# Reordering of the last two row tiles (turn, router logits, norm, store) around the sample top-k, and of the first expert's row gather

A Trainium2 kernel in raw Bass, reviewed for correctness before it was run.

## The reference

~~~python
import math
import jax, jax.numpy as jnp
from jax import lax
import numpy as np
D_MODEL = 1024
BATCH = 1
SEQ = 256
DEPTH = 1
DEC_BATCH = 1
DEC_SEQ = 512
PAST_LEN = 128
GLA_HEADS = 4
GLA_DK = 64
GLA_DV = 128
GLA_GATE_RANK = 16
GLA_TAU = 16.0
GLA_CHUNK = 64
DIFF_HEADS = 4
DIFF_DH = 64
DIFF_DV = 2 * DIFF_DH
Q_BLOCK = 128
ROPE_THETA = 10000.0
N_EXPERTS = 16
EC_FACTOR = 2
D_EXPERT = 2 * D_MODEL
RMS_EPS = 1e-6
GLA_QK = GLA_HEADS * GLA_DK
GLA_V = GLA_HEADS * GLA_DV
DIFF_QK = DIFF_HEADS * 2 * DIFF_DH
DIFF_V = DIFF_HEADS * DIFF_DV
MIX_WIDTH = GLA_V + DIFF_V
IN_SIZES = (GLA_QK, GLA_QK, GLA_V, GLA_V, GLA_GATE_RANK, GLA_GATE_RANK, DIFF_QK, DIFF_QK, DIFF_V)
IN_WIDTH = sum(IN_SIZES)
kernel_name = "hymba_gla_diffattn_ec_moe_encoder"
def rms_norm(x, gain):
    xf = x.astype(jnp.float32)
    y = xf * lax.rsqrt(jnp.mean(xf * xf, axis=-1, keepdims=True) + RMS_EPS)
    return y * gain.astype(jnp.float32)
def lambda_init(layer):
    return 0.8 - 0.6 * math.exp(-0.3 * layer)
def apply_rope(x):
    T, dh = x.shape[1], x.shape[-1]
    inv_freq = jnp.power(ROPE_THETA, -jnp.arange(0, dh, 2, dtype=jnp.float32) / dh)
    ang = jnp.arange(T, dtype=jnp.float32)[:, None] * inv_freq[None, :]
    cos = jnp.cos(ang)[None, :, None, None, :]
    sin = jnp.sin(ang)[None, :, None, None, :]
    x1, x2 = x[..., : dh // 2], x[..., dh // 2:]
    return jnp.concatenate([x1 * cos - x2 * sin, x2 * cos + x1 * sin], axis=-1)
def gla_chunked(q, k, v, log_a, strict):
    B, T, H, DK = q.shape
    DV = v.shape[-1]
    C = GLA_CHUNK
    N = T // C
    def blk(t):
        return t.reshape(B, N, C, H, t.shape[-1]).transpose(0, 3, 1, 2, 4).astype(jnp.float32)
    q, k, v, log_a = blk(q), blk(k), blk(v), blk(log_a)
    b = jnp.cumsum(log_a, axis=3)
    b_mid = b[:, :, :, C // 2 - 1: C // 2, :]
    b_last = b[:, :, :, C - 1: C, :]
    scores = jnp.einsum('bhncd,bhnsd->bhncs', q * jnp.exp(b - b_mid), k * jnp.exp(b_mid - b))
    idx = jnp.arange(C)
    mask = (idx[:, None] > idx[None, :]) if strict else (idx[:, None] >= idx[None, :])
    scores = jnp.where(mask, scores, 0.0)
    o_intra = jnp.einsum('bhncs,bhnse->bhnce', scores, v)
    u = jnp.einsum('bhncd,bhnce->nbhde', k * jnp.exp(b_last - b), v)
    decay = jnp.exp(b_last[:, :, :, 0, :]).transpose(2, 0, 1, 3)
    def step(s, inp):
        d, du = inp
        return d[..., None] * s + du, s
    s0 = jnp.zeros((B, H, DK, DV), jnp.float32)
    _, s_prev = lax.scan(step, s0, (decay, u))
    o_inter = jnp.einsum('bhncd,nbhde->bhnce', q * jnp.exp(b), s_prev)
    o = o_intra + o_inter
    return o.transpose(0, 2, 3, 1, 4).reshape(B, T, H, DV)
def gla_mixer(q, k, v, og, lr_f, lr_b, wg_f, bg_f, wg_b, bg_b, norm_g):
    B, T, _ = q.shape
    q = q.reshape(B, T, GLA_HEADS, GLA_DK).astype(jnp.float32) * (GLA_DK ** -0.5)
    k = k.reshape(B, T, GLA_HEADS, GLA_DK)
    v = v.reshape(B, T, GLA_HEADS, GLA_DV)
    z_f = (lr_f @ wg_f).astype(jnp.float32) + bg_f.astype(jnp.float32)
    z_b = (lr_b @ wg_b).astype(jnp.float32) + bg_b.astype(jnp.float32)
    la_f = (jax.nn.log_sigmoid(z_f) / GLA_TAU).reshape(B, T, GLA_HEADS, GLA_DK)
    la_b = (jax.nn.log_sigmoid(z_b) / GLA_TAU).reshape(B, T, GLA_HEADS, GLA_DK)
    o_f = gla_chunked(q, k, v, la_f, False)
    fl = lambda t: jnp.flip(t, axis=1)
    o_b = fl(gla_chunked(fl(q), fl(k), fl(v), fl(la_b), True))
    o = rms_norm(o_f + o_b, norm_g).reshape(B, T, GLA_V)
    return o * jax.nn.silu(og.astype(jnp.float32))
def diff_attention(q, k, v, qn_g, kn_g, lq1, lk1, lq2, lk2, norm_g, lam_init):
    B, T, _ = q.shape
    q = q.reshape(B, T, DIFF_HEADS, 2, DIFF_DH)
    k = k.reshape(B, T, DIFF_HEADS, 2, DIFF_DH)
    v = v.reshape(B, T, DIFF_HEADS, DIFF_DV).astype(jnp.float32)
    q = apply_rope(rms_norm(q, qn_g)) * (DIFF_DH ** -0.5)
    k = apply_rope(rms_norm(k, kn_g))
    f32 = jnp.float32
    lam = (jnp.exp(jnp.sum(lq1.astype(f32) * lk1.astype(f32)))
           - jnp.exp(jnp.sum(lq2.astype(f32) * lk2.astype(f32))) + lam_init)
    nb = T // Q_BLOCK
    qb = q.reshape(B, nb, Q_BLOCK, DIFF_HEADS, 2, DIFF_DH).transpose(1, 0, 2, 3, 4, 5)
    def block(qblk):
        s = jnp.einsum('bqhmd,bkhmd->bhmqk', qblk, k)
        p = jax.nn.softmax(s, axis=-1)
        w = p[:, :, 0] - lam * p[:, :, 1]
        return jnp.einsum('bhqk,bkhe->bqhe', w, v)
    o = lax.map(block, qb)
    o = o.transpose(1, 0, 2, 3, 4).reshape(B, T, DIFF_HEADS, DIFF_DV)
    o = rms_norm(o, norm_g) * (1.0 - lam_init)
    return o.reshape(B, T, DIFF_V)
def expert_choice_ffn(h, w_router, w_gate, w_up, w_down):
    B, T, D = h.shape
    n = B * T
    cap = max(1, EC_FACTOR * n // N_EXPERTS)
    xt = h.reshape(n, D)
    aff = jax.nn.softmax((xt @ w_router).astype(jnp.float32), axis=-1)
    gates, idx = lax.top_k(aff.T, cap)
    xe = xt[idx]
    a = jnp.einsum('ecd,edf->ecf', xe, w_gate)
    u = jnp.einsum('ecd,edf->ecf', xe, w_up)
    ye = jnp.einsum('ecf,efd->ecd', jax.nn.silu(a) * u, w_down).astype(jnp.float32)
    ye = ye * gates[..., None]
    out = jnp.zeros((n, D), jnp.float32).at[idx.reshape(-1)].add(ye.reshape(-1, D))
    return out.reshape(B, T, D)
def encoder_layer(x, layer, norm1_g, w_in, gla_wg_f, gla_bg_f, gla_wg_b, gla_bg_b, gla_norm_g,
                  qk_norm_q, qk_norm_k, lambda_q1, lambda_k1, lambda_q2, lambda_k2, diff_norm_g,
                  w_out, norm2_g, w_router, w_gate, w_up, w_down):
    dt = x.dtype
    h = rms_norm(x, norm1_g).astype(dt)
    proj = h @ w_in
    offs = [int(o) for o in np.cumsum(IN_SIZES)[:-1]]
    gq, gk, gv, gog, glr_f, glr_b, dq, dk, dv = jnp.split(proj, offs, axis=-1)
    a = gla_mixer(gq, gk, gv, gog, glr_f, glr_b, gla_wg_f, gla_bg_f, gla_wg_b, gla_bg_b, gla_norm_g)
    d = diff_attention(dq, dk, dv, qk_norm_q, qk_norm_k, lambda_q1, lambda_k1, lambda_q2,
                       lambda_k2, diff_norm_g, lambda_init(layer))
    mix = jnp.concatenate([a, d], axis=-1).astype(dt)
    x = x + (mix @ w_out).astype(dt)
    h2 = rms_norm(x, norm2_g).astype(dt)
    x = x + expert_choice_ffn(h2, w_router, w_gate, w_up, w_down).astype(dt)
    return x
def setup_inputs(seed: int = 0) -> dict:
    key = jax.random.key(seed)
    ks = jax.random.split(key, 24)
    f32 = jnp.float32
    nrm = lambda k, shape, scale: jax.random.normal(k, shape, f32) * scale
    gain = lambda k, n: 1.0 + 0.01 * jax.random.normal(k, (DEPTH, n), f32)
    return {
        "x_prompt": jax.random.normal(ks[0], (BATCH, SEQ, D_MODEL), f32),
        "x_sample": jax.random.normal(ks[1], (DEC_BATCH, DEC_SEQ, D_MODEL), f32),
        "norm1_g": gain(ks[2], D_MODEL),
        "w_in": nrm(ks[3], (DEPTH, D_MODEL, IN_WIDTH), D_MODEL ** -0.5),
        "gla_wg_f": nrm(ks[4], (DEPTH, GLA_GATE_RANK, GLA_QK), GLA_GATE_RANK ** -0.5),
        "gla_bg_f": nrm(ks[5], (DEPTH, GLA_QK), 0.1),
        "gla_wg_b": nrm(ks[6], (DEPTH, GLA_GATE_RANK, GLA_QK), GLA_GATE_RANK ** -0.5),
        "gla_bg_b": nrm(ks[7], (DEPTH, GLA_QK), 0.1),
        "gla_norm_g": gain(ks[8], GLA_DV),
        "qk_norm_q": gain(ks[9], DIFF_DH),
        "qk_norm_k": gain(ks[10], DIFF_DH),
        "lambda_q1": nrm(ks[11], (DEPTH, DIFF_DH), 0.1),
        "lambda_k1": nrm(ks[12], (DEPTH, DIFF_DH), 0.1),
        "lambda_q2": nrm(ks[13], (DEPTH, DIFF_DH), 0.1),
        "lambda_k2": nrm(ks[14], (DEPTH, DIFF_DH), 0.1),
        "diff_norm_g": gain(ks[15], DIFF_DV),
        "w_out": nrm(ks[16], (DEPTH, MIX_WIDTH, D_MODEL), MIX_WIDTH ** -0.5),
        "norm2_g": gain(ks[17], D_MODEL),
        "w_router": nrm(ks[18], (DEPTH, D_MODEL, N_EXPERTS), D_MODEL ** -0.5),
        "w_gate": nrm(ks[19], (DEPTH, N_EXPERTS, D_MODEL, D_EXPERT), D_MODEL ** -0.5),
        "w_up": nrm(ks[20], (DEPTH, N_EXPERTS, D_MODEL, D_EXPERT), D_MODEL ** -0.5),
        "w_down": nrm(ks[21], (DEPTH, N_EXPERTS, D_EXPERT, D_MODEL), D_EXPERT ** -0.5),
    }
def reference(x_prompt, x_sample, norm1_g, w_in, gla_wg_f, gla_bg_f, gla_wg_b, gla_bg_b,
              gla_norm_g, qk_norm_q, qk_norm_k, lambda_q1, lambda_k1, lambda_q2, lambda_k2,
              diff_norm_g, w_out, norm2_g, w_router, w_gate, w_up, w_down):
    y_prompt = x_prompt
    y_sample = x_sample
    for l in range(DEPTH):
        lw = (norm1_g[l], w_in[l], gla_wg_f[l], gla_bg_f[l], gla_wg_b[l], gla_bg_b[l],
              gla_norm_g[l], qk_norm_q[l], qk_norm_k[l], lambda_q1[l], lambda_k1[l],
              lambda_q2[l], lambda_k2[l], diff_norm_g[l], w_out[l], norm2_g[l],
              w_router[l], w_gate[l], w_up[l], w_down[l])
        y_prompt = encoder_layer(y_prompt, l, *lw)
        y_sample = encoder_layer(y_sample, l, *lw)
    return (y_prompt, y_sample)
_drawn_inputs = setup_inputs
def setup_inputs(seed=0):
    import zlib
    import numpy as np
    out = dict(_drawn_inputs(seed))
    spreads = {}
    factors = {'norm1_g': 3.751,
     'gla_bg_f': 3.957,
     'gla_bg_b': 3.818,
     'gla_norm_g': 28.106,
     'qk_norm_q': 5.307,
     'qk_norm_k': 6.133,
     'lambda_k2': 2.758,
     'diff_norm_g': 97.638,
     'norm2_g': 17.052}
    for name, (base, spread) in spreads.items():
        noise = np.random.default_rng([zlib.crc32(name.encode()), seed]).standard_normal(out[name].shape)
        drawn = base * np.exp(spread * noise) if base else spread * noise
        out[name] = __import__('jax').numpy.asarray(drawn.astype(out[name].dtype))
    for name, factor in factors.items():
        out[name] = (out[name] * factor).astype(out[name].dtype)
    return out
~~~

## The kernel before

This version passed the check below.

Parts that the change does not touch are left out, as marked.

~~~python
from contextlib import ExitStack
import numpy as np
import concourse.bass as bass
from concourse import mybir
from concourse.alu_op_type import AluOpType as ALU
ACT = mybir.ActivationFunctionType
F32 = mybir.dt.float32
F32R = mybir.dt.float32r
U32 = mybir.dt.uint32
AX_X = mybir.AxisListType.X
P = 128
D = 1024
KD = D // P
T_PROMPT, T_SAMPLE = 256, 512
TOK = T_PROMPT + T_SAMPLE
NT = TOK // P
GROUPS = ((0, 2), (2, 4))
HEADS = 4
DK, DV = 64, 128
RANK = 16
CHUNK = 64
NCH = TOK // CHUNK
SL = 512
C_QK, C_V, C_OG, C_LR = 0, 512, 1024, 1536
C_DQ, C_DK, C_DV = 1568, 2080, 2592
SLICES = (C_QK, C_V, C_DQ, C_OG, C_DK, C_DV)
FIRST = 2
BODY = 4 * NT
ORDER = (2, 3, 4, 5, 0, 1)
POS = {t: p for p, t in enumerate(ORDER)}
FILL = {1: [("unit", 0, 0)], 3: [("unit", 1, 0)],
# ... lines 32 to 37 left out
STEP = {x: i for i, xs in FILL.items() for x in xs}
HALF_LOWS = {8: (0,), 9: (1,), 10: (2,), 11: (3,), 12: (4,), 13: (5,), 14: (6,), 15: (7,)}
LAST_HALVES = ((0, 0), (0, 1), (1, 0), (1, 1))
LAST_BANK = {(0, 0): 4, (0, 1): 5, (1, 0): 6, (1, 1): 1}
EPS = 1e-6
TAU = 16.0
LAM_INIT = 0.2
NE = 16
FE = 2 * D
CAP_P, CAP_S = 2 * T_PROMPT // NE, 2 * T_SAMPLE // NE
CAP = CAP_P + CAP_S
FS = 512
NS = FE // FS
FC = FS // P
NQ = NE * NS
RAW = 8
CONV = 4
AHEAD = 3
TW = 2048
# ... lines 57 to 102 left out
def build(nc, a, y_prompt, y_sample, h2_prompt, h2_sample):
    ctx = ExitStack()
    with ctx:
        def sb(name, shape, dt=F32):
            return ctx.enter_context(nc.sbuf_tensor(name, shape, dt))
        def sem(name):
            return ctx.enter_context(nc.semaphore(name))
        ps = ctx.enter_context(nc.psum_tensor("ps", [P, 8, 512], F32))
# ... lines 111 to 130 left out
        Q = at("Q", 65536, [P, HEADS, TOK])
        K = at("K", 77824, [P, HEADS, TOK])
        V = at("V", 90112, [P, NT, SL])
        VD = at("VD", 77824, [P, NT, SL])
        QT = at("QT", 114688, [P, HEADS, TOK])
        KT = at("KT", 126976, [P, HEADS, TOK])
        OA = at("OA", 65536, [P, HEADS, NT, DV])
        OG = at("OG", 102400, [P, NT, SL])
        OD = at("OD", 90112, [P, NT, SL])
# ... lines 140 to 142 left out
        X = at("X", 139264, [P, NT, D])
# ... lines 144 to 189 left out
        XE = at("XE", 188416, [P, D])
        tabf = at("tabf", 208896, [P, 4 * CAP])
        GR = 96
# ... lines 193 to 246 left out
        s_rt2, s_hn2, s_tr2, s_h2a, s_h2d = (sem(n) for n in
            ("root2", "normed2", "h2_turned", "h2T_from_act", "h2T_from_dve"))
        s_h2w = [sem(f"h2_stored{b}") for b in range(2)]
        s_lg, s_lmx, s_lex, s_aff, s_afT, s_afc = (sem(n) for n in
            ("router_logits", "router_max", "router_exp", "affinity", "affinity_turned", "affinity_copied"))
        s_vals = sem("top_values_listed")
        s_top, s_topT, s_route = sem("top_ready"), sem("top_turned"), sem("routes_ready")
# ... lines 254 to 256 left out
        s_gat, s_xtp, s_xth, s_xtl = (sem(n) for n in
            ("rows_gathered", "rows_turned", "xT_high", "xT_low"))
        s_silu, s_hid, s_hT, s_gth, s_gtl = (sem(n) for n in
            ("silu_of_gate", "hidden_ready", "hidden_turned", "hiddenT_high", "hiddenT_low"))
# ... lines 261 to 265 left out
        UNITS = tile_plan()
        NCONST = 17
# ... lines 268 to 278 left out
        LR_COPIED = freed_count(unit_of("lr", 0, 1))
        n_free_a = sum(evacuated_by(k[0]) == "act" for k in UNITS)
        n_free_q = sum(evacuated_by(k[0]) == "scaled" for k in UNITS)
        TILES = weight_plan()
        NTI = len(TILES)
# ... lines 284 to 287 left out
        FILLED = [x for xs in FILL.values() for x in xs]
        HALVES = [x for x in FILLED if x[0] == "half"] + [("half", t, f) for t, f in LAST_HALVES]
        BANKS, EARLIER = [], []
        for u, (kind, s, t) in enumerate(UNITS):
            if u >= len(UNITS) - 2:
                b = 6 + u - (len(UNITS) - 2)
            elif kind == "rope" and t % NT < 2:
                b = 6 + t % 2
            else:
# ... lines 297 to 322 left out
        ATT = [(g, h, t) for g in (1, 0) for t in range(GROUPS[g][1]) for h in range(HEADS)]
        block = ctx.enter_context(nc.Block())
        @block.sync
        def _(sp):
# ... lines 327 to 400 left out
            def store_h2(t):
                p = POS[t]
                sp.wait_ge(s_hn2, p + 1)
                rows = h2_prompt[t * P:(t + 1) * P, :] if t < 2 else h2_sample[(t - 2) * P:(t - 1) * P, :]
                sp.dma_start(rows, hn[:, p % 2, :]).then_inc(s_h2w[p % 2], 16)
            for t in ORDER[:4]:
                store_rows(t)
# ... lines 408 to 419 left out
            for b in range(2):
                sp.wait_ge(s_h2w[b], 16 * (NT // 2))
        @block.gpsimd
        def _(pool):
# ... lines 424 to 433 left out
            def swap_halves(v):
# ... lines 435 to 438 left out
                B = tabs[:, 2 * s + 1, pos, :]
# ... lines 440 to 476 left out
                pool.indirect_dma_start(out=XE[CAP_S:CAP, :], out_offset=None, in_=h2_prompt,
                                        in_offset=bass.IndirectOffsetOnAxis(ap=pidx[0:CAP_P, e:e + 1], axis=0))\
                    .then_inc(s_gat, 16)
            def gather(e):
                pool.wait_ge(s_xtp, 2 * e)
                gather_sample(e)
                gather_prompt(e)
            def add_rows(e):
                if e >= 1:
                    pool.wait_ge(s_add, 32 * e)
                pool.wait_ge(s_y, 2 * (e + 1))
                if e == NE - 1:
                    pool.wait_ge(s_ylast, 2)
                pool.indirect_dma_start(out=y_sample[0],
                                        out_offset=bass.IndirectOffsetOnAxis(ap=sidx[0:CAP_S, e:e + 1], axis=0),
                                        in_=Ys[e % 2][0:CAP_S, :], in_offset=None, compute_op=ALU.add)\
                    .then_inc(s_add, 16)
                pool.indirect_dma_start(out=y_prompt[0],
                                        out_offset=bass.IndirectOffsetOnAxis(ap=pidx[0:CAP_P, e:e + 1], axis=0),
                                        in_=Yp[e % 2][0:CAP_P, :], in_offset=None, compute_op=ALU.add)\
                    .then_inc(s_add, 16)
            pool.wait_ge(s_clear, 2)
            pool.wait_ge(s_top, CAP_S // 8)
            pool.tensor_copy(valr[0:NE, :], topv[0:NE, :])
            pool.tensor_copy(valr[32:32 + NE, :], topv[32:32 + NE, ::-1]).then_inc(s_vals, 1)
            pool.wait_ge(s_vals, 1)
            pool.wait_ge(s_lg, NT)
            pool.memset(XTh[0][:, :, CAP:P].bitcast(F32), 0.0)
            pool.memset(XTl[0][:, :, CAP:P].bitcast(F32), 0.0)
            for j in range(2):
                pool.memset(gTh[j][:, :, CAP:P].bitcast(F32), 0.0)
                pool.memset(gTl[j][:, :, CAP:P].bitcast(F32), 0.0).then_inc(s_pad, 1)
            pool.wait_ge(s_route, 1)
            pool.wait_ge(s_h2w[0], 16 * 3)
            pool.wait_ge(s_h2w[1], 16 * 2)
            gather_sample(0)
            pool.wait_ge(s_h2w[1], 16 * 3)
            pool.memset(XTh[1][:, :, CAP:P].bitcast(F32), 0.0)
            pool.memset(XTl[1][:, :, CAP:P].bitcast(F32), 0.0).then_inc(s_pad, 1)
            pool.wait_ge(s_route, 2)
            gather_prompt(0)
            pool.memset(nlam[:, 1:2], 0.0).then_inc(s_issued, 1)
            gather(1)
            pool.wait_ge(s_out, 16 * NT)
            pool.wait_ge(s_tables, 1)
            for e in range(NE):
                if e + 2 < NE:
                    gather(e + 2)
                add_rows(e)
        @block.tensor
        def _(pe):
            def bank(b):
                return ps[:, b, :]
            def turn_norm(t):
                pe.wait_ge(s_hn1, t + 1)
                if t >= 2:
                    pe.wait_ge(s_ht_d, 2 * (t - 1))
                for k in range(KD):
                    mm = pe.transpose(ps[:, 4 + 2 * (t % 2) + k // 4, (k % 4) * P:(k % 4 + 1) * P],
                                      hn[:, t % 2, k * P:(k + 1) * P], ident[:])
                    if k % 4 == 3:
                        mm.then_inc(s_tr1, 1)
            def three(out, lh, ll, rh, rl, k, first=0, last=KD - 1):
                pe.matmul(out, lh, rh, start=(k == first), stop=False)
                pe.matmul(out, ll, rh, start=False, stop=False)
                return pe.matmul(out, lh, rl, start=False, stop=(k == last))
            def slice_ready(n, k):
                pe.wait_ge(s_wih, KD * n + k + 1)
                pe.wait_ge(s_wil, KD * n + k + 1)
            def unit(kind, s, t):
# ... lines 547 to 550 left out
                if kind == "qk":
                    t0, n = GROUPS[t]
                    pe.wait_ge(s_ht_d, 2 * (t0 + n))
                    for k in range(KD):
                        if s == 0 and t == 0:
                            slice_ready(0, k)
                        mm = three(ps[:, b, 0:n * P].rearrange("p (t c) -> p t c", t=n),
                                   wih[:, k, s * P:(s + 1) * P], slice_low[0][:, k, s * P:(s + 1) * P],
                                   HTh[:, k, t0 * P:(t0 + n) * P].rearrange("p (t c) -> p t c", t=n),
                                   HTl[:, t0:t0 + n, k, :], k)
                elif kind == "lr":
                    if t == 0:
                        pe.wait_ge(s_lrh, 1)
# ... lines 564 to 566 left out
                    for k in range(KD):
# ... lines 568 to 571 left out
                        if k == 0:
                            pe.matmul(both[0:2 * RANK], wlrh[:, k, :], HTl[:, t0:t0 + n, k, :], start=False, stop=False)
                elif kind == "gate":
                    t0, n = GROUPS[t]
                    if s == 0 and t == 0:
                        pe.wait_ge(s_wg, 64)
                        pe.wait_ge(*LR_COPIED)
                    mm = pe.matmul(ps[:, b, 0:n * P], wg[:, s, :], lrT[:, t0 * P:(t0 + n) * P],
                                   start=True, stop=True)
                elif kind == "rope":
                    pe.wait_ge(s_rope, t + 1)
                    for h in range(HEADS):
# ... lines 584 to 591 left out
            def scores(h, g):
                t0, n = GROUPS[g]
                if g == 0:
# ... lines 595 to 597 left out
                    if h % 2:
                        pe.wait_ge(*freed_count(unit_of("rope", 0, roped_at((h - 1) * NT + 4)[-1])))
                elif h >= 1:
                    pe.wait_ge(s_oc, 2 * h)
                for t in range(n):
# ... lines 603 to 687 left out
            def fill(x):
# ... lines 689 to 693 left out
                if kind == "unit":
                    unit("tok", len(SLICES) - 1, t)
                elif kind == "turn":
                    pe.wait_ge(s_mixa, POS[t] + 1)
                    for k in range(4):
                        mm = pe.transpose(ps[:, bank_, k * P:(k + 1) * P], OA[:, k, t, :], ident[:])
                    mm.then_inc(s_mta_a, 1)
                elif kind == "dturn":
                    diff_turned(t)
                elif kind == "dhalf":
                    diff_half(t, f)
                else:
                    gla_half(t, f, bank_, 3)
            def gla_half(t, f, bank_, last):
                pe.wait_ge(s_mla, POS[t] + 1)
                for k in range(4):
                    pe.wait_ge(s_woh, KD * f + k + 1)
                    pe.wait_ge(s_wol, KD * f + k + 1)
                    mm = three(ps[:, bank_, :], MTh[:, k, t * P:(t + 1) * P], MTl[:, t, k, :],
                               wout_high[f][:, k, :], wout_low[f][:, k, :], k, 0, last)
                mm.then_inc(s_opa, 1)
            def diff_turned(t):
                pe.wait_ge(s_mix, POS[t] + 1)
                for k in range(4):
                    mm = pe.transpose(ps[:, turn_bank(t), k * P:(k + 1) * P], OD[:, t, k * P:(k + 1) * P], ident[:])
                mm.then_inc(s_mt, 1)
            def diff_half(v, f, first=4):
                pe.wait_ge(s_mtd, POS[v] + 1)
                for k in range(4, KD):
                    pe.wait_ge(s_woh, KD * f + k + 1)
                    pe.wait_ge(s_wol, KD * f + k + 1)
                    mm = three(ps[:, diff_bank(v, f), :], MTh[:, k - 4, v * P:(v + 1) * P], MTl[:, v, k - 4, :],
                               wout_high[f][:, k, :], wout_low[f][:, k, :], k, first, KD - 1)
                mm.then_inc(s_op, 1)
            def rows_turned(v):
                p = POS[v]
                if p == 0:
                    pe.wait_ge(s_p, 2 * len(ATT))
                for f in range(2):
                    pe.wait_ge(s_x1, 2 * p + f + 1)
                    if p >= 1:
                        pe.wait_ge(s_h2d if f else s_h2a, p)
                    for k in range(4):
                        mm = pe.transpose(ps[:, 2 + f, k * P:(k + 1) * P],
                                          X[:, v, (4 * f + k) * P:(4 * f + k + 1) * P], ident[:])
                    mm.then_inc(s_tr2, 1)
            for i in range(len(ATT) + 4):
                if i < len(ATT):
                    g, h, t = ATT[i]
                    t0, n = GROUPS[g]
                    if i >= 2:
                        pe.wait_ge(s_p, 2 * (i - 1))
                    for m in range(2):
                        r = slice(m * DK, (m + 1) * DK)
                        mm = pe.matmul(ps[:, 2 * (i % 2) + m, 0:n * P],
                                       QT[r, h, (t0 + t) * P:(t0 + t + 1) * P],
                                       KT[r, h, t0 * P:(t0 + n) * P], start=True, stop=True)
                    mm.then_inc(s_s, 1)
                if i < len(ATT):
                    for x in FILL.get(i, ()):
                        fill(x)
                if 3 <= i < len(ATT) + 3:
                    v = i - 3
                    n = GROUPS[ATT[v][0]][1]
                    if v == 0:
                        pe.wait_ge(s_oc, 2 * HEADS)
                    pe.wait_ge(s_w, v + 1)
                    if v >= 1:
                        pe.wait_ge(s_wtc, v)
                    for k in range(n):
                        mm = pe.transpose(ps[:, 4, k * P:(k + 1) * P],
                                          wmix[v % 2][:, k * P:(k + 1) * P], ident[:])
                    mm.then_inc(s_wt, 1)
                if i == len(ATT) + 3:
                    rows_turned(2)
                if i >= len(ATT):
                    for x in FILL.get(i, ()):
                        fill(x)
                if i >= 4:
                    v = i - 4
                    g, h, t = ATT[v]
                    t0, n = GROUPS[g]
                    pe.wait_ge(s_wtc, v + 1)
                    if v >= 1:
                        pe.wait_ge(s_pvc, v)
                    for k in range(n):
                        mm = pe.matmul(ps[:, 5, 0:DV], wT[v % 2][:, k, :],
                                       VD[:, t0 + k, h * DV:(h + 1) * DV], start=(k == 0), stop=(k == n - 1))
                    mm.then_inc(s_pv, 1)
            def router_logits(v):
                c, p = logit_column(v), POS[v]
                if p == 0:
                    pe.wait_ge(s_wrg, 1)
                for k in range(KD):
                    if k % 4 == 0:
                        pe.wait_ge(s_h2d if k else s_h2a, p + 1)
                    mm = pe.matmul(ps[:, 7, c:c + NE], h2T[p % 2][:, k, :], wr[:, k, :],
                                   start=(k == 0), stop=(k == KD - 1))
                mm.then_inc(s_lg, 1)
            pe.wait_ge(s_wtc, len(ATT))
            gla_half(0, 0, LAST_BANK[0, 0], None)
            rows_turned(3)
            pe.wait_ge(*fill_read(last_in_bank(7)))
            router_logits(2)
            rows_turned(4)
            router_logits(3)
            rows_turned(5)
            router_logits(4)
            pe.wait_ge(s_pvc, len(ATT))
            gla_half(0, 1, LAST_BANK[0, 1], None)
            router_logits(5)
            diff_turned(0)
            pe.wait_ge(*fill_read(last_in_bank(6)))
            gla_half(1, 0, LAST_BANK[1, 0], None)
            pe.wait_ge(s_aff, 1)
            for j in range(2):
                mm = pe.transpose(ps[0:GR, 7, (2 + j) * P:(3 + j) * P], afft[:, j].rearrange("p g e -> p (g e)"), ident[:])
            mm.then_inc(s_afT, 1)
            gla_half(1, 1, LAST_BANK[1, 1], None)
            pe.wait_ge(s_mtd, POS[0] + 1)
            diff_turned(1)
            diff_half(0, 0, None)
            diff_half(0, 1, None)
            diff_half(1, 0, None)
            rows_turned(0)
            diff_half(1, 1, None)
            router_logits(0)
            rows_turned(1)
            router_logits(1)
            pe.wait_ge(s_vals, 1)
            pe.transpose(ps[0:CAP_S, 3, 0:CAP_S], valr, ident[0:CAP_S, 0:CAP_S])
            pe.wait_ge(s_cand, 1)
            pe.transpose(ps[0:CAP_S, 3, CAP_S:P], idxr, ident[0:CAP_S, 0:CAP_S]).then_inc(s_topT, 1)
            pe.wait_ge(s_aff, 2)
            for j in range(2):
                mm = pe.transpose(ps[0:GR, 2, j * P:(j + 1) * P], afft[:, j].rearrange("p g e -> p (g e)"), ident[:])
            mm.then_inc(s_afT, 1)
            def keep_busy(n):
                for _ in range(n):
                    pe.matmul(ps[:, 0, :], wh[:, 0, 0:P], wh[:, 0, 0:512], start=True, stop=True)
            pe.wait_ge(s_wh, 1)
            keep_busy(40)
            pe.wait_ge(s_tables, 1)
            def turn_rows(e, half):
                if half == 0:
                    pe.wait_ge(s_gat, 32 * (e + 1))
                elif e >= 1:
                    pe.wait_ge(s_xtl, 2 * e + 1)
                for k in range(4 * half, 4 * half + 4):
                    mm = pe.transpose(ps[:, rows_bank(e, half), (k % 4) * CAP:(k % 4 + 1) * CAP],
                                      XE[0:CAP, k * P:(k + 1) * P], ident[0:CAP, 0:CAP])
                mm.then_inc(s_xtp, 1)
            def products(out, parts, rhs_h, rhs_l, first, last):
                hi, lo = parts
                pe.matmul(out, hi, rhs_h, start=first, stop=False)
                pe.matmul(out, lo, rhs_h, start=False, stop=False)
                return pe.matmul(out, hi, rhs_l, start=False, stop=last)
            def use_tile(n):
                kind, q, part_ = TILES[n]
                c = n % CONV
                pe.wait_ge(s_wl, n + 1)
                if kind in "gu":
                    h_, l_ = (w[:, c, :].rearrange("p (k f) -> p k f", k=4) for w in (wh, wl))
                    b = (0 if kind == "g" else 2) + q % 2
                    j = q // NS % 2
                    for k in range(4):
                        kk = 4 * part_ + k
                        mm = products(ps[:, b, :], (XTh[j][:, kk, :], XTl[j][:, kk, :]),
                                      h_[:, k, :], l_[:, k, :], kk == 0, kk == KD - 1)
                else:
                    h_, l_ = (w[:, c, :].rearrange("p (f d) -> p f d", f=2) for w in (wh, wl))
                    s = q % NS
                    final = n == NTI - 1
                    for f, half in ((0, 0), (1, 0), (0, 1), (1, 1)) if final else ((0, 0), (0, 1), (1, 0), (1, 1)):
                        ff = 2 * part_ + f
# ... lines 869 to 917 left out
        def _(act):
# ... lines 919 to 922 left out
            def root(out, sums, done):
                act.activation(out, sums, ACT.Sqrt, scale=1.0 / D, bias=eps[:, 0:1]).then_inc(done, 1)
            def high_parts(n, steps=range(KD)):
                if n >= 1:
                    act.wait_ge(s_unit, slice_end(n - 1))
                if n >= 1:
                    act.wait_ge(s_win[n % 2], 16 * (n // 2 + n % 2))
                for k in steps:
                    if n == 0:
                        act.wait_ge(s_win0[k // 2], 16)
                    act.mul(wih[:, k, :], slice_raw[n % 2][:, k, :], gcol1[:, k:k + 1]).then_inc(s_wih, 1)
            def norm_root(t):
                act.wait_ge(s_x[t], 16)
                ch.link(act.activation(junk1[:], X[:, t, :], ACT.Square, accum_out=st[:, t:t + 1]))
                root(st[:, 16 + t:17 + t], st[:, t:t + 1], s_rt1)
            def norm_turned(t, halves=(0, 1)):
                for f in halves:
                    act.wait_ge(s_tr1, 2 * t + f + 1)
                    act.copy(HTh[:, 4 * f:4 * f + 4, t * P:(t + 1) * P],
                             ps[:, 4 + 2 * (t % 2) + f, :].rearrange("p (k c) -> p k c", k=4)).then_inc(s_ht_a, 1)
            def copy_unit(kind, s, t):
# ... lines 944 to 946 left out
                if kind == "qk":
                    t0, n = (0, T_PROMPT) if t == 0 else (T_PROMPT, T_SAMPLE)
                    dst, sc = (Q, DK ** -0.5) if s < 2 else (K, 1.0)
                    for half in range(2):
# ... lines 951 to 953 left out
                        last = act.mul(dst[DK:P, h, t0:t0 + n], src, sc)
                elif kind == "lr":
                    t0, n = (0, T_PROMPT) if t == 0 else (T_PROMPT, T_SAMPLE)
                    last = act.copy(lrT[:, t0:t0 + n], ps[0:4 * RANK, b, 0:n])
                elif kind == "rope":
                    dst, j = (QT if t < NT else KT), t % NT
                    last = act.copy(dst[:, :, j * P:(j + 1) * P],
# ... lines 961 to 1170 left out
                    diff_root(ORDER[(i - 8) // 4])
            def rows_squared(v):
                act.wait_ge(s_x1, 2 * (POS[v] + 1))
                ch.link(act.activation(junk[:], X[:, v, :], ACT.Square, accum_out=st[:, v:v + 1]))
            def rows_root(v):
                rows_squared(v)
                root(st[:, 16 + v:17 + v], st[:, v:v + 1], s_rt2)
            def rows_inverse_root(v):
                r = st[:, 32 + root_place(v):33 + root_place(v)]
                ch.link(act.activation(r, st[:, v:v + 1], ACT.Ln, scale=1.0 / D, bias=eps[:, 0:1]))
                act.activation(r, r, ACT.Exp, scale=-0.5).then_inc(s_rt2, 1)
            def h2_copied(v, f):
                p = POS[v]
                act.wait_ge(s_tr2, 2 * p + f + 1)
                if p >= 2:
                    act.wait_ge(s_lg, p - 1)
                act.copy(h2T[p % 2][:, 4 * f:4 * f + 4, :], ps[:, 2 + f, :].rearrange("p (k c) -> p k c", k=4))\
                    .then_inc(s_h2d if f else s_h2a, 1)
            def affinity_exp(part, n):
                act.wait_ge(s_lmx, n)
                act.activation(part, part, ACT.Exp).then_inc(s_lex, 1)
            h2_copied(2, 0)
            diff_root(ORDER[NT - 1])
            act.preload_act_table_set("sqrt_and_others")
            rows_root(2)
            for v in ORDER[1:4]:
                h2_copied(v, 0)
                rows_root(v)
            act.preload_act_table_set("natural_log_exp_and_others")
            diff_high(0)
            affinity_exp(afft[:, :, 0:2, 0:NE], 1)
            diff_high(1)
            rows_squared(0)
            h2_copied(0, 0)
            h2_copied(0, 1)
            rows_inverse_root(0)
            rows_squared(1)
            h2_copied(1, 0)
            rows_inverse_root(1)
            affinity_exp(afft[:, :, 2, 0:NE], 2)
            def split(n):
                act.wait_ge(s_land[n % RAW], 16 * (n // RAW + 1))
                if n >= CONV:
                    act.wait_ge(s_used, n - CONV + 1)
                act.copy(wh[:, n % CONV, :], raw[:, n % RAW, :]).then_inc(s_wh, 1)
            def xt_copy(e, half):
                act.wait_ge(s_xtp, 2 * e + (half + 1))
                act.copy(XTh[e % 2][:, 4 * half:4 * half + 4, 0:CAP],
                         ps[:, rows_bank(e, half), 0:4 * CAP].rearrange("p (k c) -> p k c", k=4)).then_inc(s_xth, 1)
            def gated(e):
                act.wait_ge(*tile_used("d", NS * e + NS - 1))
                if e >= 2:
                    act.wait_ge(s_add, 32 * (e - 1))
                for half in range(2):
                    c = slice(half * 512, (half + 1) * 512)
                    act.mul(Ys[e % 2][0:CAP_S, c], ps[0:CAP_S, 4 + half, :], gate[0:CAP_S, e:e + 1])
                    act.mul(Yp[e % 2][0:CAP_P, c], ps[CAP_S:CAP, 4 + half, :], gate[CAP_S:CAP, e:e + 1])\
                        .then_inc(s_y, 1)
            def turned(q):
                act.wait_ge(s_hT, q + 1)
                act.copy(gTh[act_buffer(q)][:, :, 0:CAP], ps[:, 6, 0:FC * CAP].rearrange("p (f c) -> p f c", f=FC)).then_inc(s_gth, 1)
            act.wait_ge(s_op, 2 * NT)
            for n in range(AHEAD):
                split(n)
            act.wait_ge(s_tables, 1)
            xt_copy(0, 0)
            xt_copy(0, 1)
            for n in range(NTI):
                kind, q, part_ = TILES[n]
                if part_ == 0 and kind == "u" and q >= 1:
                    turned(q - 1)
# ... lines 1242 to 1260 left out
        def _(dve):
            ch = Chain(dve, s_dve)
            def low_parts(n, steps=range(KD)):
                for k in steps:
                    dve.wait_ge(s_wih, KD * n + k + 1)
                    dve.scalar_tensor_tensor(slice_low[n % 2][:, k, :], slice_raw[n % 2][:, k, :], gcol1[:, k:k + 1],
                                             wih[:, k, :].bitcast(F32), ALU.mult, ALU.subtract).then_inc(s_wil, 1)
            def normed(t):
# ... lines 1269 to 1272 left out
                dve.tensor_scalar(hn[:, t % 2, :], X[:, t, :], st[:, 16 + t:17 + t], None, ALU.mult)\
                    .then_inc(s_hn1, 1)
            def norm_low(t, halves=(0, 1)):
                for f in halves:
                    dve.wait_ge(s_ht_a, 2 * t + f + 1)
                    dve.tensor_tensor(HTl[:, t, 4 * f:4 * f + 4, :],
# ... lines 1279 to 1514 left out
            def beside(i):
# ... lines 1516 to 1524 left out
                for x in FILL.get(i, ()):
                    if x[0] == "turn":
                        gla_turned_low(x[1])
                    elif x[0] == "half":
                        gla_half_added(x)
                    elif x[0] == "dhalf":
                        diff_half_added(x[1], x[2])
                for k in HALF_LOWS.get(i, ()):
# ... lines 1533 to 1566 left out
            roots2 = st[:, 32:32 + NT]
            def rows_normed(v):
                p = POS[v]
                r = roots2[:, root_place(v):root_place(v) + 1]
# ... lines 1571 to 1575 left out
                if p >= 2:
                    dve.wait_ge(s_h2w[p % 2], 16 * (p // 2))
                dve.scalar_tensor_tensor(hn[:, p % 2, :], X[:, v, :], r, gnorm2[:],
                                         ALU.mult, ALU.mult).then_inc(s_hn2, 1)
            def root_refined(v):
                dve.wait_ge(s_rt2, POS[v] + 1)
                newton(roots2[:, root_place(v):root_place(v) + 1], st[:, v:v + 1], st[:, 168:169], D)
            dve.memset(afft[:], 0.0).then_inc(s_clear, 1)
            dve.memset(tabf[:, 128:256], 0.0).then_inc(s_clear, 1)
            def h2_copied(v):
                p = POS[v]
                dve.wait_ge(s_tr2, 2 * p + 2)
                if p >= 2:
                    dve.wait_ge(s_lg, p - 1)
                dve.tensor_copy(h2T[p % 2][:, 4:8, :], ps[:, 3, :].rearrange("p (k c) -> p k c", k=4)).then_inc(s_h2d, 1)
            logit = ps[:, 7, 0:6 * 32].rearrange("p (j g e) -> p j g e", j=2, g=3)
# ... lines 1592 to 1599 left out
            def affinity_scaled(part, stat, n):
# ... lines 1601 to 1604 left out
                dve.tensor_tensor(part, part, stat.unsqueeze(len(shape) - 1).broadcast_to(shape), ALU.mult)\
                    .then_inc(s_aff, 1)
            h2_copied(2)
            gla_turned_low(1)
            diff_mixed(0)
            h2_copied(3)
            rows_normed(2)
            h2_copied(4)
            rows_normed(3)
            h2_copied(5)
            diff_mixed(1)
            rows_normed(4)
            rows_normed(5)
            sample = afft[:, :, 0:2, 0:NE]
            dve.wait_ge(s_clear, 2)
            dve.wait_ge(s_lg, 4)
            affinity_shifted(sample, logit[:, :, 0:2, 0:NE], root_of[:, :, 0:2].unsqueeze(3), stat_of[:, :, 0:2], 1)
            diff_low(0)
            affinity_scaled(sample, stat_of[:, :, 0:2], 1)
            def top_eight(rows, c, values, n, more):
                dve.max(topv[rows, c:c + 8], values).then_inc(s_top, 1)
                dve.wait_ge(s_top, n)
                ch.link(dve.max_index(topi[rows, c:c + 8], topv[rows, c:c + 8], values))
                if more:
                    ch.link(dve.match_replace(aff[rows, :], topv[rows, c:c + 8], values, -1.0))
            both = slice(0, CAP_S)
            dve.wait_ge(s_afT, 1)
            for c in range(0, CAP_S, 8):
                top_eight(both, c, ps[both, 7, 2 * P:4 * P] if c == 0 else aff[both, :], c // 8 + 1, c + 8 < CAP_S)
                if c == 8:
                    diff_low(1)
                elif c == 16:
                    diff_half_added(0, 0)
                elif c == 24:
                    diff_half_added(0, 1)
                elif c == 40:
                    diff_half_added(1, 0)
                elif c == 48:
                    diff_half_added(1, 1)
                    root_refined(0)
                    h2_copied(1)
            ch.mark(dve.tensor_copy(idxr[0:NE, :], topi[0:NE, :]))
            dve.tensor_copy(idxr[32:32 + NE, :], topi[32:32 + NE, ::-1]).then_inc(s_cand, 1)
            root_refined(1)
            prompt = afft[:, :, 2, 0:NE]
            dve.wait_ge(s_lg, NT)
            affinity_shifted(prompt, logit[:, :, 2, 0:NE], root_of[:, :, 2].unsqueeze(2), stat_of[:, :, 2], 2)
            affinity_scaled(prompt, stat_of[:, :, 2], 2)
            first, second = slice(0, NE), slice(32, 32 + NE)
            val, idx = cand[:, 0:CAP_S], cand[:, CAP_S:2 * CAP_S]
            n = CAP_S
            dve.wait_ge(s_topT, 1)
            ch.link(dve.tensor_copy(cand[0:n, :], ps[0:n, 3, 0:P]))
            ch.mark(dve.tensor_tensor(take[0:n, :], val[0:n, first], val[0:n, second], ALU.is_ge))
            ch.link(dve.scalar_tensor_tensor(shift[0:n, :], idx[0:n, first], -float(2 * P), idx[0:n, second],
                                             ALU.add, ALU.subtract))
            ch.link(dve.tensor_tensor(shift[0:n, :], shift[0:n, :], take[0:n, :], ALU.mult))
            dve.scalar_tensor_tensor(sidx[0:n, :], idx[0:n, second], float(2 * P), shift[0:n, :],
                                     ALU.add, ALU.add).then_inc(s_route, 1)
            ch.mark(dve.tensor_tensor(gate[0:n, 0:NE], val[0:n, first], val[0:n, second], ALU.max))
            rows_normed(0)
            rows_normed(1)
            rest = slice(CAP_S, GR)
            dve.wait_ge(s_afT, 2)
            for c in range(0, CAP_P, 8):
                top_eight(rest, c, ps[rest, 2, 0:2 * P] if c == 0 else aff[rest, :], CAP_S // 8 + c // 8 + 1, c + 8 < CAP_P)
            dve.transpose(pidx[0:CAP_P, :], topi[rest, 0:CAP_P]).then_inc(s_route, 1)
            dve.transpose(gate[rest, :], topv[rest, 0:CAP_P]).then_inc(s_tables, 1)
            def split(n):
                dve.wait_ge(s_wh, n + 1)
                dve.tensor_tensor(wl[:, n % CONV, :], raw[:, n % RAW, :], wh[:, n % CONV, :].bitcast(F32),
                                  ALU.subtract).then_inc(s_wl, 1)
            def xt_copy(e, half):
                dve.wait_ge(s_xth, 2 * e + (half + 1))
                dve.tensor_tensor(XTl[e % 2][:, 4 * half:4 * half + 4, 0:CAP],
                                  ps[:, rows_bank(e, half), 0:4 * CAP].rearrange("p (k c) -> p k c", k=4),
                                  XTh[e % 2][:, 4 * half:4 * half + 4, 0:CAP].bitcast(F32), ALU.subtract).then_inc(s_xtl, 1)
            def turned(q):
                dve.wait_ge(s_gth, q + 1)
                dve.tensor_tensor(gTl[act_buffer(q)][:, :, 0:CAP], ps[:, 6, 0:FC * CAP].rearrange("p (f c) -> p f c", f=FC),
                                  gTh[act_buffer(q)][:, :, 0:CAP].bitcast(F32), ALU.subtract).then_inc(s_gtl, 1)
            dve.wait_ge(s_issued, 1)
            split(0)
            xt_copy(0, 0)
            xt_copy(0, 1)
            for n in range(1, AHEAD):
                split(n)
            for n in range(NTI):
                kind, q, part_ = TILES[n]
                if part_ == 0 and kind == "u" and q >= 1:
                    turned(q - 1)
                if part_ == 0 and q // NS + 1 < NE and (kind, q % NS) in (("u", 1), ("d", 0)):
                    xt_copy(q // NS + 1, 0 if kind == "u" else 1)
                if n >= 1 and TILES[n - 1][0] == "u" and TILES[n - 1][2] == 1:
                    qq = TILES[n - 1][1]
# ... lines 1700 to 1711 left out
_INPUTS = ("x_prompt", "x_sample", "norm1_g", "w_in", "gla_wg_f", "gla_bg_f", "gla_wg_b", "gla_bg_b",
           "gla_norm_g", "qk_norm_q", "qk_norm_k", "lambda_q1", "lambda_k1", "lambda_q2", "lambda_k2",
           "diff_norm_g", "w_out", "norm2_g", "w_router", "w_gate", "w_up", "w_down")
def shape_constants():
# ... lines 1716 to 1719 left out
    A = np.concatenate([cos, cos], 1).reshape(4, P, DK).transpose(1, 0, 2)
    B = np.concatenate([-sin, sin], 1).reshape(4, P, DK).transpose(1, 0, 2)
# ... lines 1722 to 1731 left out
def kernel(**inputs):
# ... lines 1733 to 1738 left out
    for name, x in data.items():
        arrays[f"in_{name}"] = x
        aps[name] = nc.dram_tensor(f"in_{name}", x.shape, mybir.dt.from_np(x.dtype), kind="ExternalInput").ap()
    y_prompt = nc.dram_tensor("y_prompt", (1, T_PROMPT, D), F32, kind="ExternalOutput").ap()
    y_sample = nc.dram_tensor("y_sample", (1, T_SAMPLE, D), F32, kind="ExternalOutput").ap()
    h2_prompt = nc.dram_tensor("h2_prompt_rows", (T_PROMPT, D), F32, kind="Internal").ap()
    h2_sample = nc.dram_tensor("h2_sample_rows", (T_SAMPLE, D), F32, kind="Internal").ap()
# ... lines 1746 to 1749 left out
~~~

## The change

The change shortens the stretch between the end of the out-projection and the first expert. The turn of tile 1 and the router logits of tile 0 are split into halves and interleaved, so the tensor engine works while the other half is being copied. The root of tile 0 moves earlier, and both prompt row norms move ahead of the sample route, into time spent waiting for the turned candidates. The first sample gather then waits only for the four stored sample tiles, and the full store counts are awaited after it.

~~~diff
--- before.py
+++ after.py
@@ -506,11 +506,12 @@
             for j in range(2):
                 pool.memset(gTh[j][:, :, CAP:P].bitcast(F32), 0.0)
                 pool.memset(gTl[j][:, :, CAP:P].bitcast(F32), 0.0).then_inc(s_pad, 1)
             pool.wait_ge(s_route, 1)
-            pool.wait_ge(s_h2w[0], 16 * 3)
+            pool.wait_ge(s_h2w[0], 16 * 2)
             pool.wait_ge(s_h2w[1], 16 * 2)
             gather_sample(0)
+            pool.wait_ge(s_h2w[0], 16 * 3)
             pool.wait_ge(s_h2w[1], 16 * 3)
             pool.memset(XTh[1][:, :, CAP:P].bitcast(F32), 0.0)
             pool.memset(XTl[1][:, :, CAP:P].bitcast(F32), 0.0).then_inc(s_pad, 1)
             pool.wait_ge(s_route, 2)
@@ -724,13 +725,13 @@
                     pe.wait_ge(s_wol, KD * f + k + 1)
                     mm = three(ps[:, diff_bank(v, f), :], MTh[:, k - 4, v * P:(v + 1) * P], MTl[:, v, k - 4, :],
                                wout_high[f][:, k, :], wout_low[f][:, k, :], k, first, KD - 1)
                 mm.then_inc(s_op, 1)
-            def rows_turned(v):
+            def rows_turned(v, halves=(0, 1)):
                 p = POS[v]
                 if p == 0:
                     pe.wait_ge(s_p, 2 * len(ATT))
-                for f in range(2):
+                for f in halves:
                     pe.wait_ge(s_x1, 2 * p + f + 1)
                     if p >= 1:
                         pe.wait_ge(s_h2d if f else s_h2a, p)
                     for k in range(4):
@@ -779,18 +780,19 @@
                     for k in range(n):
                         mm = pe.matmul(ps[:, 5, 0:DV], wT[v % 2][:, k, :],
                                        VD[:, t0 + k, h * DV:(h + 1) * DV], start=(k == 0), stop=(k == n - 1))
                     mm.then_inc(s_pv, 1)
-            def router_logits(v):
+            def router_logits(v, steps=range(KD)):
                 c, p = logit_column(v), POS[v]
                 if p == 0:
                     pe.wait_ge(s_wrg, 1)
-                for k in range(KD):
+                for k in steps:
                     if k % 4 == 0:
                         pe.wait_ge(s_h2d if k else s_h2a, p + 1)
                     mm = pe.matmul(ps[:, 7, c:c + NE], h2T[p % 2][:, k, :], wr[:, k, :],
                                    start=(k == 0), stop=(k == KD - 1))
-                mm.then_inc(s_lg, 1)
+                    if k == KD - 1:
+                        mm.then_inc(s_lg, 1)
             pe.wait_ge(s_wtc, len(ATT))
             gla_half(0, 0, LAST_BANK[0, 0], None)
             rows_turned(3)
             pe.wait_ge(*fill_read(last_in_bank(7)))
@@ -816,10 +818,12 @@
             diff_half(0, 1, None)
             diff_half(1, 0, None)
             rows_turned(0)
             diff_half(1, 1, None)
-            router_logits(0)
-            rows_turned(1)
+            rows_turned(1, (0,))
+            router_logits(0, range(0, 4))
+            rows_turned(1, (1,))
+            router_logits(0, range(4, KD))
             router_logits(1)
             pe.wait_ge(s_vals, 1)
             pe.transpose(ps[0:CAP_S, 3, 0:CAP_S], valr, ident[0:CAP_S, 0:CAP_S])
             pe.wait_ge(s_cand, 1)
@@ -831,9 +835,9 @@
             def keep_busy(n):
                 for _ in range(n):
                     pe.matmul(ps[:, 0, :], wh[:, 0, 0:P], wh[:, 0, 0:512], start=True, stop=True)
             pe.wait_ge(s_wh, 1)
-            keep_busy(40)
+            keep_busy(34)
             pe.wait_ge(s_tables, 1)
             def turn_rows(e, half):
                 if half == 0:
                     pe.wait_ge(s_gat, 32 * (e + 1))
@@ -1200,13 +1204,13 @@
             diff_high(0)
             affinity_exp(afft[:, :, 0:2, 0:NE], 1)
             diff_high(1)
             rows_squared(0)
+            rows_inverse_root(0)
             h2_copied(0, 0)
             h2_copied(0, 1)
-            rows_inverse_root(0)
+            h2_copied(1, 0)
             rows_squared(1)
-            h2_copied(1, 0)
             rows_inverse_root(1)
             affinity_exp(afft[:, :, 2, 0:NE], 2)
             def split(n):
                 act.wait_ge(s_land[n % RAW], 16 * (n // RAW + 1))
@@ -1638,19 +1642,22 @@
                 elif c == 24:
                     diff_half_added(0, 1)
                 elif c == 40:
                     diff_half_added(1, 0)
+                    root_refined(0)
                 elif c == 48:
                     diff_half_added(1, 1)
-                    root_refined(0)
+                elif c == 56:
                     h2_copied(1)
             ch.mark(dve.tensor_copy(idxr[0:NE, :], topi[0:NE, :]))
             dve.tensor_copy(idxr[32:32 + NE, :], topi[32:32 + NE, ::-1]).then_inc(s_cand, 1)
+            rows_normed(0)
             root_refined(1)
             prompt = afft[:, :, 2, 0:NE]
             dve.wait_ge(s_lg, NT)
             affinity_shifted(prompt, logit[:, :, 2, 0:NE], root_of[:, :, 2].unsqueeze(2), stat_of[:, :, 2], 2)
             affinity_scaled(prompt, stat_of[:, :, 2], 2)
+            rows_normed(1)
             first, second = slice(0, NE), slice(32, 32 + NE)
             val, idx = cand[:, 0:CAP_S], cand[:, CAP_S:2 * CAP_S]
             n = CAP_S
             dve.wait_ge(s_topT, 1)
@@ -1661,10 +1668,8 @@
             ch.link(dve.tensor_tensor(shift[0:n, :], shift[0:n, :], take[0:n, :], ALU.mult))
             dve.scalar_tensor_tensor(sidx[0:n, :], idx[0:n, second], float(2 * P), shift[0:n, :],
                                      ALU.add, ALU.add).then_inc(s_route, 1)
             ch.mark(dve.tensor_tensor(gate[0:n, 0:NE], val[0:n, first], val[0:n, second], ALU.max))
-            rows_normed(0)
-            rows_normed(1)
             rest = slice(CAP_S, GR)
             dve.wait_ge(s_afT, 2)
             for c in range(0, CAP_P, 8):
                 top_eight(rest, c, ps[rest, 2, 0:2 * P] if c == 0 else aff[rest, :], CAP_S // 8 + c // 8 + 1, c + 8 < CAP_P)
~~~

## The check

The check is the build for the chip, then a run in the instruction-level simulator with its race detector on. The run must end, and the outputs must be finite and agree with the reference within bounds. The ways it can end:

A. it passes
B. a data race: two accesses to the same memory (SBUF, PSUM or DRAM) that nothing orders, a PSUM bank conflict among them
C. a semaphore race: a wait that different increments can meet, or an increment or clear that is not ordered with a wait and can change what the wait sees
D. deadlock or hang: instructions wait on each other for ever, whether the build finds the cycle, the simulator stops, or the run times out
E. NaN or inf turns up in an output or on the way
F. wrong values: finite, but they differ from the reference by more than the check allows
G. a read of memory that was never written or still holds another tile's data, or an access out of bounds
H. the build refuses the kernel: no space, an operand or instruction that the hardware rules do not allow, or a check of the builder such as low-precision accumulation
I. the chip stops the program with an error

## The review, before the run

`ORDER = (2,3,4,5,0,1)`, so tiles 0 and 1 have positions 4 and 5. Sample tiles hold positions 0 to 3.

**PE turns and counts.** `s_tr2` still rises as 9, 10 (tile 0), 11, 12 (tile 1).
- `rows_turned(1,(0,))` waits `s_x1`≥11 and `s_h2a`≥5. The second half waits `s_x1`≥12 and `s_h2d`≥5.
- ACT supplies both 5s through `h2_copied(0,0)` and `h2_copied(0,1)`, so banks 2 and 3 are read before they are rewritten.
- `s_h2d` has two writers. DVE's sixth increment needs `s_tr2`≥12, which follows `s_h2d`≥5, so the increments stay ordered.

**Split logits.** The group in bank 7 opens at k=0 and closes at k=7. Only transposes into bank 3 come between, so its written-bits survive.
- `s_lg` is incremented once per tile, at `k == KD - 1`.
- DVE's top-k read of bank 7 at c=0 precedes `s_x1`≥9, hence the new write.

**Deadlock.** Each new wait can be met.
- At c=40 `root_refined(0)` needs `s_rt2`≥5. ACT now gives it straight after `rows_squared(0)`, which needs only `s_x1`≥10 from c=24.
- At c=56, the last trip since CAP_S=64, `h2_copied(1)` needs `s_tr2`≥12. PE reaches that from c=40, c=48 and ACT's copies.
- ACT's `h2_copied(1,0)` needs 11, which PE gives after `h2_copied(0,0)`.
- `rows_normed(0)` needs `s_h2w[0]`≥32, from position 2's store. Part of SP's order is hidden, but no cycle is visible.

**Norms.** `s_hn2` still counts tile 0 as 5 and tile 1 as 6. The `root_refined` calls precede the norms that use them. X rows are complete: `s_rt2` 5 and 6 follow `s_x1` 10 and 12.

**Semaphore reading.** The third store on `s_h2w[0]` is issued only after DVE saw 32. A Pool wait for 32 therefore cannot be met by mixed partial increments. The old code used the same pattern on `s_h2w[1]`.

**DRAM.** Counts of 32 and 32 cover all four sample tiles, which are everything `gather_sample(0)` reads. `gather_prompt(0)` still follows 48 and 48.

**SBUF written by the gather.** This is the place that deserves the least trust. `gather_sample(0)` fills `XE[0:CAP_S, :]`, and XE is placed by hand: `at("XE", 188416, [P, D])`, 4096 bytes. `hn[:, b, :]` is also 4096 bytes.
- The old code waited for 48 on `s_h2w[0]` but only 32 on `s_h2w[1]`. Sample rows alone need 32 on each. The extra 16 on buffer 0 is tile 0's prompt row, which the sample gather does not read.
- It is what one would write if XE reused `hn[:, 0, :]`, whose last reader is that store.
- The other waits fit such a layout. XTh[0]/XTl[0] are cleared after `s_lg` reaches NT (h2T free), and XTh[1]/XTl[1] after `s_h2w[1]` reaches 48 (hn buffer 1 free).
- From XE's end at 192512 to `tabf` at 208896 is 16384 bytes, exactly four XT tiles.

With that overlay the new order has a hole. DVE writes `hn[:, 0, :]` in `rows_normed(0)`, and SP issues the store that reads it. Pool then passes `s_route`≥1 and `s_h2w[0]`≥32, and the gather writes partitions 0 to 63 of the same bytes.

`s_route` proves that the norm was written, not that its store has finished. DVE never waits for 48, and Pool does so only after the gather. The store and the gather would be unordered, even if the store usually finishes first.

The definition of `hn` is hidden, so the overlay is inferred. If the 48 was only conservative, the rest holds.

**Minor.** `keep_busy(34)` changes no counts. No operand shape, dtype or arithmetic changes, so build refusal and numeric drift are unlikely.

A 0.34, B 0.54, C 0.03, D 0.04, E 0.01, F 0.02, G 0.01, H 0.005, I 0.005

Forecast: B

## The result

The version failed with a data race.

~~~text
RaceCondition: Single-core race (core 0)
WRITE(XE_136) without proper synchronization with prior op READ(hn_83) that updates h2_stored0 to 48, but this WRITE only waited on h2_stored0 >= 32. Both are SDMA packets (numbered per (queue, engine) ring, over the whole run, in the order their producers registered them): prior is packets on HWDGE queue of SP (qSPDynamicHW) engines 0,1,2,3,4,5,6,7,8,9,10,11,12,13,14,15 (#61 on engine 0); current is packets on SWDGE queue 0 (qPoolDynamic) engines 0,1,2,3,4,5,6,7,8,9,10,11,12,13,14,15 (#4 on engine 0): different DMA queues, and nothing but a waited semaphore orders packets across queues. Remed [cut]
Prior Instruction I-231 :  SP DMACopy wait:S[normed2]>=5 out=[dt.float32@h2_prompt_rows_set:[[1024, 128], [1, 1024]]] in=[dt.float32@hn_83_set:[[2048, 128], [1, 1024]]] queue=qSPDynamicHW mode=Copy oob_is_err=True cce_op=AluOpType.bypass single_packet=False ant_dge_precooked=True  update:S[h2_stored0]+=16
Current Instruction I-1093 :  PL DMACopy out=[dt.float32@XE_136_set:[[1024, 64], [1, 1024]]] in=[dt.float32@h2_sample_rows_set:[[1024, 512], [1, 1024]], dt.uint32@tabf_137_set+352:[[384, 64], [1, 1]], R[Pool_last_index_1091]] queue=qPoolDynamic mode=Copy oob_is_err=True cce_op=AluOpType.bypass single_packet=False ant_dge_precooked=False  update:S[rows_gathered]+=16
~~~

## The repair

A later version passed the same check. Against the failing version:

~~~diff
--- before.py
+++ after.py
@@ -501,22 +501,21 @@
             pool.tensor_copy(valr[32:32 + NE, :], topv[32:32 + NE, ::-1]).then_inc(s_vals, 1)
             pool.wait_ge(s_vals, 1)
             pool.wait_ge(s_lg, NT)
             pool.memset(XTh[0][:, :, CAP:P].bitcast(F32), 0.0)
             pool.memset(XTl[0][:, :, CAP:P].bitcast(F32), 0.0)
             for j in range(2):
                 pool.memset(gTh[j][:, :, CAP:P].bitcast(F32), 0.0)
                 pool.memset(gTl[j][:, :, CAP:P].bitcast(F32), 0.0).then_inc(s_pad, 1)
             pool.wait_ge(s_route, 1)
-            pool.wait_ge(s_h2w[0], 16 * 2)
+            pool.wait_ge(s_h2w[0], 16 * 3)
             pool.wait_ge(s_h2w[1], 16 * 2)
             gather_sample(0)
-            pool.wait_ge(s_h2w[0], 16 * 3)
             pool.wait_ge(s_h2w[1], 16 * 3)
             pool.memset(XTh[1][:, :, CAP:P].bitcast(F32), 0.0)
             pool.memset(XTl[1][:, :, CAP:P].bitcast(F32), 0.0).then_inc(s_pad, 1)
             pool.wait_ge(s_route, 2)
             gather_prompt(0)
             pool.memset(nlam[:, 1:2], 0.0).then_inc(s_issued, 1)
             gather(1)
             pool.wait_ge(s_out, 16 * NT)
             pool.wait_ge(s_tables, 1)
~~~

## Why

**The fault.** The change weakens one wait in front of the first sample gather and puts the full count after it:

- `pool.wait_ge(s_h2w[0], 16 * 2)` replaces `pool.wait_ge(s_h2w[0], 16 * 3)`.
- `gather_sample(0)` follows.
- `pool.wait_ge(s_h2w[0], 16 * 3)` now comes only after it.

**What each count covers.** `ORDER = (2, 3, 4, 5, 0, 1)`, and `store_h2` reads `hn[:, p % 2, :]` and raises `s_h2w[p % 2]` by 16. Buffer 0 serves positions 0, 2 and 4, which are tiles 2, 4 and 0. A count of 32 therefore means that tiles 2 and 4 are stored. The third increment, to 48, is tile 0's store.

The gather's source is `h2_sample`, so 32 on each semaphore covers every row that it reads. Its destination needs more. The tool pairs a write of `XE_136` with a read of `hn_83`, so the two share bytes. The 48 was the guard for that shared memory as well as a count of stored rows.

**The message, item by item.**
- The prior instruction is an SP copy that waits for `normed2` ≥ 5 and writes the start of `h2_prompt_rows`. Tile 0 has position 4, and `store_h2` waits for `p + 1`, which is 5. It brings `h2_stored0` to 48.
- The current instruction is a Pool copy from `h2_sample_rows` into 64 partitions of XE, and `CAP_S` is 64. Every later gather follows the waits for 48, so this is `gather_sample(0)`.

**The order of events.** On DVE, `rows_normed(0)` now runs before the increment of `s_route`, so tile 0's row is in `hn[:, 0, :]` and SP may be storing it. Pool passes `pool.wait_ge(s_route, 1)`, 32 and 32, and starts the gather. `s_route` shows that the norm was written. It does not show that the store has finished reading. The two copies are on different queues, and the semaphore count that tells of the store's end, 48, is waited for too late.

**The repair.** It restores `pool.wait_ge(s_h2w[0], 16 * 3)` before `gather_sample(0)`. The gather then starts only after tile 0's store has completed, which is a real ordering of the two accesses and so a cure. Removing the later wait for 48 is tidying: the same engine has already waited for that value. The new wait can be met, because `rows_normed(0)` needs only `s_h2w[0]` ≥ 32 for its buffer and stands ahead of the `s_route` increment.

The repair leaves the half turns, the split router logits, the reordered ACT calls, the hoisted norms and `keep_busy(34)` as they were, and it passed. None of them caused this failure. Moving `rows_normed(0)` back while keeping 32 would still leave the gather unordered against the norm's write or the store (not run).

`s_h2w[1]` needs only 32 before the gather. The versions before the change and after the repair both passed with 32 there.

**Not settled.** `hn`'s address is not printed, so the exact extent of the overlap is not known. Whether any value went wrong in the failing run is not shown, since the run stopped at the race.

## On a chip

Yes, it could do harm: if the gather's writes landed before tile 0's store had read partitions 0 to 63, sample rows would go into `h2_prompt`, and the experts could be given wrong rows for prompt tokens. This rests on the code and on the Trainium skill's "DMA: Bandwidth & Descriptors", which says that only a waited completion semaphore orders two such transfers; how often the timing would expose it on a chip is not run.

## The review in hindsight

The review was right in the letter and in the place. The deciding step was to ask why the old waits were unequal: "The extra 16 on buffer 0 is tile 0's prompt row, which the sample gather does not read." A count that the source did not need had to protect something else, and the equal size of XE and one `hn` buffer pointed to the destination.

The second good step was to separate the proofs: "`s_route` proves that the norm was written, not that its store has finished." The tool names exactly that pair, the gather's write against the store's read, with 32 waited and 48 needed.

The overlay was an inference, marked as such, and the message confirms it. No real flaw was found in the argument.

## What to carry to other kernels

Before lowering a wait, account for every unit of the old count by both what the transfer reads and what it overwrites. A count larger than the source needs may be the only guard for a destination that shares bytes with another buffer, above all where tensors are placed at hand-chosen addresses. A semaphore from the producer of a buffer does not show that a DMA reading the buffer has finished; a wait for that DMA's own completion count, or something ordered after such a wait, does.
